# A change to a kernel

A Trainium2 kernel in raw Bass. Each change is traced through the code before it is run; then its result is given, and at the end why.

## The inputs

From the reference program:

~~~python
D_MODEL = 1024
BATCH = 1
SEQ = 512
DEPTH = 1
EPS = 1e-6
GLA_HEADS = 4
GLA_DK = 64
GLA_DV = 128
GLA_GATE_RANK = 16
GLA_TAU = 16.0
GLA_CHUNK = 64
DSA_HEADS = 8
DSA_Q_RANK = 256
DSA_KV_RANK = 128
DSA_HEAD_DIM = 64
DSA_V_DIM = 64
IDX_HEADS = 8
IDX_DIM = 32
DSA_TOPK_MAX = 256
Q_BLOCK = 128
MLSTM_HEADS = 4
MLSTM_DQK = 64
MLSTM_DV = 128
MLSTM_CONV = 4
MLSTM_CHUNK = 64
N_EXPERTS = 64
TOP_K = 6
N_GROUPS = 8
TOPK_GROUPS = 4
EXPERT_FF = 256
SHARED_FF = 256
ROUTED_SCALE = 2.5
TOKEN_BLOCK = 128
GLA_QK = GLA_HEADS * GLA_DK
GLA_V = GLA_HEADS * GLA_DV
DSA_V = DSA_HEADS * DSA_V_DIM
MLSTM_QK = MLSTM_HEADS * MLSTM_DQK
MLSTM_V = MLSTM_HEADS * MLSTM_DV
IN_SIZES = (GLA_QK, GLA_QK, GLA_V, GLA_V, GLA_GATE_RANK,
            DSA_Q_RANK, DSA_KV_RANK, IDX_DIM, IDX_HEADS,
            MLSTM_QK, MLSTM_QK, MLSTM_V, MLSTM_HEADS, MLSTM_HEADS, MLSTM_V,
            3 * D_MODEL)
N_IN = sum(IN_SIZES)
kernel_name = 'hybrid_gla_dsa_mlstm_moe'
~~~

The reference program's inputs, by name, type and shape:

~~~text
x: float32 [1, 512, 1024]
c: float32 [1, 1024]
ada_w: float32 [1, 1024, 6144]
ada_b: float32 [1, 6144]
norm_mix: float32 [1, 1024]
norm_ffn: float32 [1, 1024]
w_in: float32 [1, 1024, 6592]
gla_w_a2: float32 [1, 16, 256]
gla_b_a: float32 [1, 256]
gla_norm: float32 [1, 512]
dsa_norm_q: float32 [1, 256]
dsa_norm_kv: float32 [1, 128]
dsa_w_uq: float32 [1, 256, 8, 64]
dsa_w_uk: float32 [1, 128, 8, 64]
dsa_w_uv: float32 [1, 128, 8, 64]
dsa_w_qi: float32 [1, 256, 8, 32]
mlstm_conv: float32 [1, 4, 512]
mlstm_b_i: float32 [1, 4]
mlstm_b_f: float32 [1, 4]
mlstm_norm: float32 [1, 512]
w_up_a: float32 [1, 512, 1024]
w_up_b: float32 [1, 512, 1024]
w_up_c: float32 [1, 512, 1024]
w_o: float32 [1, 1024, 1024]
router_w: float32 [1, 1024, 64]
router_bias: float32 [1, 64]
exp_w_gate: float32 [1, 64, 1024, 256]
exp_w_up: float32 [1, 64, 1024, 256]
exp_w_down: float32 [1, 64, 256, 1024]
sh_w_gate: float32 [1, 1024, 256]
sh_w_up: float32 [1, 1024, 256]
sh_w_down: float32 [1, 256, 1024]
norm_final: float32 [1024]
~~~

## The kernel

This version passes the check below. Parts that the changes do not touch are left out, as marked.

~~~python
from contextlib import ExitStack
import numpy as np
import concourse.bass as bass
from concourse import mybir
F32 = mybir.dt.float32
F32R = mybir.dt.float32r
I32 = mybir.dt.int32
U32 = mybir.dt.uint32
ALU = mybir.AluOpType
ACT = mybir.ActivationFunctionType
AX = mybir.AxisListType.X
P = 128
BANKS = 8
EPS = 1e-6
NEG_MASK = -1e30
NEG_FUTURE = -1e38
NEG_TAKEN = -3e38
IN_SIZES = dict(qa=256, ka=256, va=512, ga=512, a_lr=16, cq=256, ckv=128, k_idx=32, w_idx=8,
                qc=256, kc=256, vc=512, ic=4, fc=4, oc=512, gates=3072)
COL = {}
_at = 0
for _n, _w in IN_SIZES.items():
    COL[_n] = _at
    _at += _w
def tile_cols(i, n=P):
    return slice(i * n, (i + 1) * n)
def merge_steps():
    return [(m, b) for m in range(0, 8, 2) for b in range(3)]
def wo_order():
    return [(i, q) for q in range(2) for i in range(4)] + [(i, q) for i in range(4) for q in (2, 3)]
def product_order():
# ... lines 32 to 83 left out
    out += [("sg0", "sg_ready", 1), ("su0", "actS_ready", 1)]
    out += [("tot", "tot_read", 1), ("sg1", "sg_ready", 2), ("ue", "ue_ready", 1), ("uc", "uc_ready", 1)]
    out += [(f"pos{i}", "slot_done", i + 1) for i in range(4)]
    out += [("lists", "lists_ready", 1), ("su1", "actS_ready", 2)]
    out += [(f"sd{i}{n}", "sd_read", 2 * i + n + 1) for i in range(4) for n in range(2)]
    return out
def hybrid_kernel(nc, a, out):
    T, D = a["x"].shape[1:]
    TT, KT = T // P, D // P
    E = a["router_w"].shape[2]
    FF = a["exp_w_gate"].shape[3]
    TOPK, GROUPS, TOPG = 6, 8, 4
    KEYS = T // 4
    UNITS = E + T * TOPK // P
# ... lines 98 to 102 left out
    with ctx:
        sems = {}
        def sem(name):
            if name not in sems:
                sems[name] = ctx.enter_context(nc.semaphore(name))
            return sems[name]
        def sb(name, shape, dt=F32):
            return ctx.enter_context(nc.sbuf_tensor(name, shape, dt))
        def sb_two(name, shape):
            with nc.sbuf_tensor(name, shape, F32) as plain:
                pass
            parts = sb(name + "_parts", shape, F32R)
            return plain, parts
        bank = [ctx.enter_context(nc.psum_tensor(f"bank{i}", [P, 512], F32)) for i in range(BANKS)]
# ... lines 117 to 120 left out
        RING = 3
        ring, ringp = sb_two("ring", [P, 2 * RING, 2048])
        arena, arenap = sb_two("arena", [P, 22528])
        ident = sb("ident", [P, P])
        ones = sb("ones", [P, P])
        causal = sb("causal", [P, P])
        before = sb("before", [P, P])
        future = sb("future", [P, P], I32)
        negc = sb("negc", [P, P])
        small = sb("small", [P, T])
# ... lines 131 to 143 left out
            def __init__(self, tensor, start=0, end=None):
                self.t, self.at, self.end = tensor, start, end
            def take(self, *shape, dt=F32, parts=P):
                n = int(np.prod(shape))
                assert self.end is None or self.at + n <= self.end, (self.at, n, self.end)
                v = self.t[0:parts, self.at:self.at + n]
                if dt not in (F32, F32R):
                    v = v.bitcast(dt)
                self.at += n
                if len(shape) == 2:
                    v = v.rearrange("p (a b) -> p a b", a=shape[0])
                elif len(shape) == 3:
                    v = v.rearrange("p (a b c) -> p a b c", a=shape[0], b=shape[1])
                elif len(shape) == 4:
                    v = v.rearrange("p (a b c d) -> p a b c d", a=shape[0], b=shape[1], c=shape[2])
                return v
        END = 22528
# ... lines 161 to 170 left out
        S = ra.take(2, TT, 2, P)
# ... lines 172 to 190 left out
        W = [rc.take(T) for _ in range(2)]
        SW = rc.take(TT, T)
# ... lines 193 to 207 left out
        rl = [rb1.take(T) for _ in range(2)]
        I_s = rb1.take(T)
        selm = craw[:, 0, :].bitcast(I32)
        wi0 = sb("wi0", [8, T])
        top8 = sb("top8", [P, 8])
        rb2 = Region(arena, rb.at, END)
        Pn, PT, olT = rb2.take(8, T), rb2.take(TT, T), rb2.take(8, T)
        L = [rb2.take(T) for _ in range(2)]
        nmax, psum = sb("nmax", [P, 8]), sb("psum", [P, 8])
        modB = arena[:, 18432:22528].rearrange("p (a b) -> p a b", a=4)
# ... lines 218 to 221 left out
        rm.at = 6144
# ... lines 223 to 236 left out
        for b in (1, 0):
            w_at[b] = rw_.at
            rw_.at += 6144
        def pieces(t, at):
            return [t[:, at + 2048 * k:at + 2048 * k + 2048] for k in range(3)]
        w_raw = [pieces(ringf, w_at[b]) for b in range(2)]
        w_lo = [pieces(ringp[:].rearrange("p s n -> p (s n)"), w_at[b]) for b in range(2)]
        w_hi = [pieces(arenap, 6144 * b) for b in range(2)]
        re.at = 12288
        nfin = re.take(D)
# ... lines 247 to 269 left out
        wk = sb("wk", [P, TT, 8])
        slotf, sloti = sb("slotf", [P, TOPK]), sb("sloti", [P, 3, TOPK], I32)
        placef = sb("placef", [P, 2, TOPK])
        row1 = sb("row1", [P, TT, TOPK])
        LISTS = UNITS + 2
        toks, rows_y, absent = (sb(n, [P, LISTS], I32) for n in ("toks", "rows_y", "absent"))
        is_row = [arena[:, at:at + TOPK * P].rearrange("p (k r) -> p k r", k=TOPK) for at in (14336, 15104)]
        is_unit = [v.rearrange("p (k u) -> p k u", k=TOPK)
                   for v in (arena[:, 13312:13312 + TOPK * LISTS], rr.take(TOPK * LISTS))]
        ucolf = sb("ucolf", [E, 1])
# ... lines 280 to 286 left out
        row_of = [sb(f"row_of{b}", [P, 1], I32) for b in range(2)]
        eall = sb("eall", [P, TT, 8])
        sgS = [oT[1][:, 2 + m, :] for m in range(2)]
        rs = Region(arena, 16384, 18432)
        actS, wtmp2 = rs.take(2, T), rs.take(T)
        yk = [arena[:, 6144 * b:6144 * b + 6144].rearrange("p (k n) -> p k n", k=TOPK) for b in range(2)]
        routed = [hT[:, 2 * b:2 * b + 2, :].rearrange("p a b -> p (a b)") for b in range(2)]
        sq_out = ring[:, 0:1, 0:D].rearrange("p a b -> p (a b)")
        h_dram = nc.dram_tensor("h_dram", [T, D], F32).ap()
        y_dram = nc.dram_tensor("y_dram", [T * TOPK, D], F32).ap()
# ... lines 297 to 299 left out
        splits = []
        def slot_view(n, off, *shape, t=ring, at=0):
            v = t[:, at + n % RING, off:off + int(np.prod(shape))]
            return v.rearrange("p (a b) -> p a b", a=shape[0])
        def load(name, parts, last, split=True):
            n = len(loads)
            loads.append((name, [(slot_view(n, off, *shape), src) for off, shape, src in parts], last))
            if split:
                splits.append(name)
        def load_cols(name, c, last, n=256):
            load(name, [(0, (8, n), w_in[:, :, c:c + n])], last)
        def load_cond(c):
            for h in range(2):
                load(f"adr{c}{h}", [(0, (4, 512), ada[:, 4 * h:4 * h + 4, 2048 + 512 * c:2560 + 512 * c])],
                     ("further_ready", 1 + 2 * c + h), split=False)
# ... lines 315 to 339 left out
        load("w_rt", [(0, (8, E), a["router_w"][0].rearrange("(p j) e -> p j e", j=8))], "rt3", split=False)
        load("w_shg", [(0, (8, 256), a["sh_w_gate"][0].rearrange("(p j) f -> p j f", j=8))], "sg1", split=False)
        load("w_shu", [(0, (8, 256), a["sh_w_up"][0].rearrange("(p j) f -> p j f", j=8))], "su1", split=False)
        load("w_shd", [(0, (2, D), a["sh_w_down"][0].rearrange("(p m) n -> p m n", m=2))], "sd31", split=False)
        load_at = {name: n for n, (name, _, _) in enumerate(loads)}
        landed = {}
        count = [0] * RING
        for n, (name, parts, _) in enumerate(loads):
            count[n % RING] += 16 * len(parts)
            landed[name] = (n % RING, count[n % RING])
        def loaded(eng, name):
            s, v = landed[name]
            eng.wait_ge(sem(f"ring_loaded{s}"), v)
        def ring_view(name, off, *shape):
            return slot_view(load_at[name], off, *shape)
        def hi_view(name, *shape):
            return slot_view(load_at[name], 0, *shape, t=ringp, at=RING)
        def lo_view(name, *shape):
            return slot_view(load_at[name], 0, *shape, t=ringp)
        def size_of(name):
            return int(np.prod(loads[load_at[name]][1][0][0].shape[1:]))
        def split_wait(eng, name, part):
            eng.wait_ge(sem(part), splits.index(name) + 1)
        def done(eng, name):
            n = number[name]
            eng.wait_ge(sem("products_done"), n + 1)
            return bank[n % BANKS]
# ... lines 367 to 376 left out
        GAPS = {"a_lr": 0, "w_idx": 32, "ic": 64, "fc": 96}
        SMALL_CLEARED, CONSTS_READY, A_CLEARED, C_CLEARED, B_CLEARED = range(1, 6)
# ... lines 379 to 382 left out
        NCONST = [0]
        @block.sync
        def _(sp):
            def const(dst, src):
                sp.dma_start(dst, src).then_inc(sem("consts_loaded"), 16)
                NCONST[0] += 16
            for name, n in (("down_used", 1), ("y_read", 2)):
                sp.sem_inc(sem(name), n)
            def rows(v, n):
                return v.rearrange("(r p) -> r p", p=P)[0:n]
# ... lines 393 to 415 left out
            def ring_load(n):
                name, parts, last = loads[n]
                if n >= RING:
                    last = loads[n - RING][2]
                    if isinstance(last, str):
                        sp.wait_ge(sem("products_done"), number[last] + 1)
                    else:
                        sp.wait_ge(sem(last[0]), last[1])
                for dst, src in parts:
                    sp.dma_start(dst, src).then_inc(sem(f"ring_loaded{n % RING}"), 16)
# ... lines 426 to 438 left out
                                 ).then_inc(sem("extra_loaded"), 16)
# ... lines 440 to 446 left out
                sp.dma_start(h_dram[P * i:P * i + P, :], h2[:, i, :]).then_inc(sem("h_stored"), 16)
            sp.wait_ge(sem("h_stored"), 16 * TT)
# ... lines 449 to 452 left out
            def load_piece(e, b, k):
                if k < 2:
                    dst = w_raw[b][k].rearrange("p (g j f) -> p g j f", g=2, j=4)
                    for g, w in enumerate(("exp_w_gate", "exp_w_up")):
                        src = a[w][0][bass.ds(e, 1)].rearrange("e (p j) f -> (e p) j f", j=8)[:, 4 * k:4 * k + 4, :]
                        sp.dma_start(dst[:, g, :, :], src).then_inc(sem(f"w_loaded{b}{k}"), 16)
                else:
                    src = a["exp_w_down"][0][bass.ds(e, 1)].rearrange("e (p m) n -> (e p) m n", m=2)
                    sp.dma_start(w_raw[b][2].rearrange("p (m n) -> p m n", m=2), src).then_inc(sem(f"w_loaded{b}2"), 16)
            def expert(u):
                return sp.value_load(uexp[0:1, bass.ds(u, 1)], min_val=0, max_val=E - 1)
# ... lines 464 to 470 left out
            with sp.Fori(0, more) as i:
                for b in range(2):
                    u = 2 * i + b
                    e = expert(u + 2)
                    for k in range(2):
                        sp.wait_ge(sem("gu_used"), 2 * u + k + 1)
                        load_piece(e, b, k)
                    e = expert(u + 1)
                    sp.wait_ge(sem("down_used"), u + 1)
                    load_piece(e, 1 - b, 2)
            e = expert(2 * more + 1)
            sp.wait_ge(sem("down_used"), 2 * more + 1)
            load_piece(e, 1, 2)
            for b in range(2):
                sp.wait_ge(sem(f"y_stored{b}"), 16 * more + 32)
            for i in range(TT):
                if i >= 2:
                    sp.wait_ge(sem("yk_used"), (TOPK - 1) * (i - 1))
                rows_ = y_dram.rearrange("(k t) n -> t k n", k=TOPK)[P * i:P * (i + 1)]
                for h in range(2):
                    k = slice(3 * h, 3 * h + 3)
                    sp.dma_start(yk[i % 2][:, k, :], rows_[:, k, :]).then_inc(sem(f"yk_loaded{i % 2}{h}"), 16)
            for i in range(TT):
                sp.wait_ge(sem("out_ready"), i + 1)
# ... lines 495 to 497 left out
        def _(pool):
            g = nc.gpsimd
            chain = [0]
            def link(ins):
                chain[0] += 1
                ins.then_inc(sem("pool_chain"), 1)
                pool.wait_ge(sem("pool_chain"), chain[0])
            g.memset(wsm, 0.0).then_inc(sem("cleared"), 1)
            g.memset(epsc[:], EPS)
# ... lines 507 to 527 left out
            def further_condition(c):
                for h in range(2):
                    loaded(pool, f"adr{c}{h}")
                    w = ring_view(f"adr{c}{h}", 0, 4, 512)
                    weights = cs[:, 4 * h:4 * h + 4].rearrange("p (j o) -> p j o", o=1).to_broadcast([P, 4, 512])
                    link(g.tensor_tensor(w, w, weights, ALU.mult))
                    link(g.tensor_tensor(w[:, 0:2, :], w[:, 0:2, :], w[:, 2:4, :], ALU.add))
                    if h == 0:
                        ins = g.tensor_tensor(cond[c], w[:, 0, :], w[:, 1, :], ALU.add)
                    else:
                        link(g.tensor_tensor(w[:, 0, :], w[:, 0, :], w[:, 1, :], ALU.add))
                        ins = g.tensor_tensor(cond[c], cond[c], w[:, 0, :], ALU.add)
                    ins.then_inc(sem("further_ready"), 1)
                    pool.wait_ge(sem("further_ready"), 2 * c + h + 1)
            pool.wait_ge(sem("hT_ready"), 8)
            pool.wait_ge(sem("small_ready"), 1)
            for t in (qE[0], qE[1], kE[0], kE[1], qcz[0], qcz[1], S):
                ins = g.memset(t, 0.0)
            ins.then_inc(sem("cleared"), 1)
            pool.wait_ge(sem("cs_ready"), 1)
            for c in range(3):
                further_condition(c)
            pool.wait_ge(sem("oTA_ready"), 4)
            pool.wait_ge(sem("mb_ready"), 3)
            g.memset(raw, 0.0)
            g.memset(ones4, 1.0)
# ... lines 554 to 556 left out
            for c in range(3, 6):
                further_condition(c)
            pool.wait_ge(sem("oTC_ready"), 4)
            g.iota(distv, pattern=[[1, 896]], base=-384, channel_multiplier=-1,
                   allow_small_or_imprecise_dtypes=True)
            g.memset(Dm, NEG_MASK).then_inc(sem("cleared"), 1)
            for c in range(6, 8):
                further_condition(c)
            pool.wait_ge(sem("x2_ready"), 4)
            pool.wait_ge(sem("lists_ready"), 1)
            for b in range(2):
                g.memset(row_of[b][:, :], T * TOPK)
                ins = g.memset(xg[b], 0.0)
            link(ins)
            pool.wait_ge(sem("h_stored"), 16 * TT)
            pool.wait_ge(sem("table_ready"), 1)
            more = pool.value_load(npair[0:1, 0:1], min_val=1, max_val=UNITS // 2 - 1)
            def gather(b):
                pool.sem_inc(sem("gathers_begun"), 1)
                g.indirect_dma_start(out=xg[b], out_offset=None, in_=h_dram[:, :],
                                     in_offset=bass.IndirectOffsetOnAxis(ap=tok_of[b][:, 0:1], axis=0),
                                     bounds_check=T - 1, oob_is_err=False).then_inc(sem(f"xg_loaded{b}"), 16)
            for b in range(2):
                g.indirect_dma_start(out=y_dram[:, :], out_offset=bass.IndirectOffsetOnAxis(ap=row_of[b][:, 0:1], axis=0),
                                     in_=xg[b], in_offset=None, bounds_check=T * TOPK - 1, oob_is_err=False
                                     ).then_inc(sem(f"y_stored{b}"), 16)
            def copy_list(dst, lists, u, n):
                g.tensor_copy(dst[:, :], lists[:, bass.ds(u, 1)]).then_inc(sem("list_copied"), 1)
                pool.wait_ge(sem("list_copied"), n)
            for b in range(2):
                copy_list(tok_of[b], toks, b, b + 1)
                gather(b)
            def scatter(b, u, stored, n):
                pool.wait_ge(sem(f"y_stored{b}"), stored)
                copy_list(row_of[b], rows_y, u, n)
                pool.wait_ge(sem("y_read"), 2 * u + 4)
                pool.sem_inc(sem("gathers_begun"), 1)
                g.indirect_dma_start(out=y_dram[:, :], out_offset=bass.IndirectOffsetOnAxis(ap=row_of[b][:, 0:1], axis=0),
                                     in_=ys[b], in_offset=None, bounds_check=T * TOPK - 1, oob_is_err=False
                                     ).then_inc(sem(f"y_stored{b}"), 16)
            pool.wait_ge(sem("turned"), 2)
            copy_list(tok_of[0], toks, 2, 3)
            gather(0)
            with pool.Fori(0, more) as i:
                for b in range(2):
                    u = 2 * i + b
                    pool.wait_ge(sem("turned"), 2 * u + 4)
                    copy_list(tok_of[1 - b], toks, u + 3, 4 * i + 2 * b + 4)
                    gather(1 - b)
                    scatter(b, u, 16 * i + 16, 4 * i + 2 * b + 5)
            for b in range(2):
                scatter(b, 2 * more + b, 16 * more + 16, 4 * more + 4 + b)
            pool.wait_ge(sem("xg_loaded0"), 16 * more + 32)
        @block.tensor
        def _(pe):
            mm = nc.tensor.matmul
            nxt = [0]
            def begin(name):
                n = nxt[0]
                assert products[n][0] == name, (products[n][0], name)
                nxt[0] += 1
                if n >= BANKS:
                    _, s, v = products[n - BANKS]
                    pe.wait_ge(sem(s), v)
                return bank[n % BANKS]
            def end(ins):
                ins.then_inc(sem("products_done"), 1)
# ... lines 624 to 627 left out
            def column_sums(name, c, sums):
                b = begin(name)
                pe.wait_ge(sem("cond_ready" if c < 4 else "further_ready"), 2 * (c % 4 if c < 4 else c - 4) + 2)
                for m in range(4):
                    ins = mm(b[:, m:m + 1], sums[:, tile_cols(m)], ones[:, 0:1], start=True, stop=True)
                end(ins)
# ... lines 634 to 654 left out
            def project(name, piece, m, hi=None, lo=None):
                b = begin(name)
                if piece:
                    n = size_of(piece) // 8
                    hi, lo = hi_view(piece, 8, n), lo_view(piece, 8, n)
                def tokens(j):
                    if name == "small":
                        pe.wait_ge(sem("hT_lo_ready"), j + 1)
                    return hT_hi[:, j, :], hT_lo[:, j, :]
                triple(b[:, :], 8, lambda j: (hi[:, j, tile_cols(m)], lo[:, j, tile_cols(m)]), tokens, name=piece)
            def project_rows(name, piece, i):
                b = begin(name)
                hi, lo = hi_view(piece, 8, 256), lo_view(piece, 8, 256)
                triple(b[:, 0:256], 8, lambda j: (hi[:, j, :], lo[:, j, :]),
                       lambda j: (hT_hi[:, j, tile_cols(i)], hT_lo[:, j, tile_cols(i)]), False, piece)
# ... lines 670 to 745 left out
            def mean_square(h):
                pe.wait_ge(sem("squares_ready"), h + 5)
                b = begin(f"msC{h}")
                end(mm(b[:, :], ones[:, :], sqC, start=True, stop=True))
# ... lines 750 to 790 left out
            pe.wait_ge(sem("extra_loaded"), 64)
# ... lines 792 to 857 left out
            for n, (m, br) in enumerate(merge_steps()):
# ... lines 859 to 866 left out
                if n < 8:
                    b = begin(f"mr{n}")
                    pe.wait_ge(sem("diag_ready"), n + 1)
                    end(mm(b[:, :], ones[:, :], cond_merge[n % 2], start=True, stop=True))
            pe.wait_ge(sem("mT_lo_ready"), 8)
# ... lines 872 to 891 left out
            loaded(pe, "w_shg")
            loaded(pe, "w_shu")
            wg, wu = ring_view("w_shg", 0, 8, 256), ring_view("w_shu", 0, 8, 256)
            def shared_up(name, w, m):
                b = begin(name)
                for j in range(8):
                    ins = mm(b[:, :], w[:, j, :].rearrange("p (f m) -> p m f", m=2)[:, m, :], hT[:, j, :],
                             start=(j == 0), stop=(j == 7))
                end(ins)
            shared_up("sg0", wg, 0)
            shared_up("su0", wu, 0)
            pe.wait_ge(sem("mall_ready"), TT)
# ... lines 904 to 918 left out
                    ins = mm(b[:, 0:E], before[:, :] if q == i else ones[:, :], mall[:, q, :],
                             start=(q == 0), stop=(q == i))
                end(ins)
            b = begin("lists")
            for i in range(TT):
                pe.wait_ge(sem("place_ready"), i + 1)
                for k in range(TOPK):
                    ins = mm(b[:, 0:LISTS], is_row[i % 2][:, k, :], is_unit[i % 2][:, k, :], start=(i == 0 and k == 0),
                             stop=(i == TT - 1 and k == TOPK - 1))
                ins.then_inc(sem("place_used"), 1) if i < TT - 1 else end(ins)
            shared_up("su1", wu, 1)
            loaded(pe, "w_shd")
            wd = ring_view("w_shd", 0, 2, D)
            pe.wait_ge(sem("actS_ready"), 2)
            for i in range(TT):
                for n in range(2):
                    b = begin(f"sd{i}{n}")
                    for m in range(2):
                        ins = mm(b[:, :], actS[:, m, tile_cols(i)], wd[:, m, 512 * n:512 * n + 512],
                                 start=(m == 0), stop=(m == 1))
                    end(ins)
            assert nxt[0] == len(products)
            for _, s, v in products[-BANKS:]:
                pe.wait_ge(sem(s), v)
            pe.wait_ge(sem("table_ready"), 1)
            more = pe.value_load(npair[0:1, 0:1], min_val=1, max_val=UNITS // 2 - 1)
            def turn(c, half):
                rows = xg[c].rearrange("t (p j) -> t j p", j=8)
                for q in range(4):
                    ins = nc.tensor.transpose(bank[half][:, tile_cols(q)], rows[:, 4 * half + q, :], ident[:, :])
                ins.then_inc(sem("turned"), 1)
            def gate_up(v, c):
                out_gu = bank[2 + c][:, :].rearrange("p (g f) -> p g f", g=2)
                for k in range(2):
# ... lines 953 to 961 left out
                    for j in range(4):
                        ins = mm(out_gu, xe_hi[c][:, tile_cols(4 * k + j)], lo[:, :, j, :], start=False,
                                 stop=(k == 1 and j == 3))
                    ins.then_inc(sem("gu_used"), 1)
            def act_turn(v, c):
                pe.wait_ge(sem("acte_ready"), v + 1)
                rows = acte[c].rearrange("t (p m) -> t m p", m=2)
                for m in range(2):
                    ins = nc.tensor.transpose(bank[6][:, tile_cols(m)], rows[:, m, :], ident[:, :])
                ins.then_inc(sem("acte_turned"), 1)
            def down(u, b):
                hi, lo = (w[b][2].rearrange("p (m n) -> p m n", m=2) for w in (w_hi, w_lo))
                pe.wait_ge(sem("ae_hi_ready"), u + 1)
                pe.wait_ge(sem("ae_lo_ready"), u + 1)
                pe.wait_ge(sem("down_hi_ready"), u + 1)
                pe.wait_ge(sem("down_lo_ready"), u + 1)
                pe.wait_ge(sem("y_read"), 2 * u + 2)
                for n in range(2):
                    terms = [(t[b][:, m, :], w[:, m, 512 * n:512 * n + 512]) for m in range(2)
                             for t, w in ((ae_hi, hi), (ae_lo, hi), (ae_hi, lo))]
                    for q, (s_, w) in enumerate(terms):
                        ins = mm(bank[4 + n][:, :], s_, w, start=(q == 0), stop=(q == 5))
                    ins.then_inc(sem("down_used" if n else "y_begun"), 1)
# ... lines 985 to 1002 left out
            down(2 * more, 0)
            act_turn(2 * more + 1, 1)
            down(2 * more + 1, 1)
        @block.scalar
        def _(act):
            A = nc.scalar.activation
            chain = [0]
            def link(ins):
                chain[0] += 1
                ins.then_inc(sem("act_chain"), 1)
                act.wait_ge(sem("act_chain"), chain[0])
# ... lines 1014 to 1017 left out
            for i in range(TT):
                link(A(junk, x[:, i, :], ACT.Square, accum_out=stat[:, i:i + 1]))
            A(stat[:, 4:8], stat[:, 0:4], ACT.Sqrt, scale=1.0 / D, bias=epsc[:, 0:1]).then_inc(sem("rms_ready"), 1)
            act.wait_ge(sem("rstd_ready"), 1)
            for i in range(TT):
                A(xn[:, i, :], x[:, i, :], ACT.Copy, scale=stat[:, 8 + i:9 + i]).then_inc(sem("xn_ready"), 1)
            def split_hi(name):
                loaded(act, name)
                n = size_of(name)
                A(hi_view(name, 1, n), ring_view(name, 0, 1, n), ACT.Copy).then_inc(sem("hi_split"), 1)
            act.wait_ge(sem("consts_loaded"), NCONST[0])
            A(wsm_hi, wsm, ACT.Copy).then_inc(sem("few_hi_ready"), 1)
            for name in ("w_qa", "w_ka", "w_va0"):
                split_hi(name)
# ... lines 1032 to 1103 left out
            def root_c(h):
                b = done(act, f"msC{h}")
                if h:
                    act.wait_ge(sem("oTC_ready"), h)
                A(rsC, b[:, :], ACT.Sqrt, scale=1.0 / P, bias=epsc[:, 0:1]).then_inc(sem("root_ready"), 1)
# ... lines 1109 to 1207 left out
            for m in range(2):
                b = done(act, f"sg{m}")
                A(sgS[m], b[:, :], ACT.Silu).then_inc(sem("sg_ready"), 1)
            act.wait_ge(sem("table_ready"), 1)
            more = act.value_load(npair[0:1, 0:1], min_val=1, max_val=UNITS // 2 - 1)
            def weights_hi(n, c, k):
                act.wait_ge(sem(f"w_loaded{c}{k}"), n)
                A(w_hi[c][k], w_raw[c][k], ACT.Copy).then_inc(sem("gu_hi_ready" if k < 2 else "down_hi_ready"), 1)
            def turned(v, c):
                for half in range(2):
                    act.wait_ge(sem("turned"), 2 * v + half + 1)
                    A(xe_hi[c][:, 512 * half:512 * half + 512], bank[half][:, :], ACT.Copy).then_inc(sem("xe_hi_ready"), 1)
            def gated(v, c):
                act.wait_ge(sem("gu_used"), 2 * v + 2)
                A(sge[c], bank[2 + c][:, 0:FF], ACT.Silu).then_inc(sem("sge_ready"), 1)
            def act_turned(u, b):
                act.wait_ge(sem("acte_turned"), u + 1)
                A(ae_hi[b], bank[6][:, 0:FF].rearrange("p (m t) -> p m t", m=2), ACT.Copy
                  ).then_inc(sem("ae_hi_ready"), 1)
            def store_y(u, b, stored):
                act.wait_ge(sem(f"y_stored{b}"), stored)
                for n in range(2):
                    if n:
                        act.wait_ge(sem("down_used"), u + 2)
                    else:
                        act.wait_ge(sem("y_begun"), u + 1)
                    A(ys[b][:, 512 * n:512 * n + 512], bank[4 + n][:, :], ACT.Copy).then_inc(sem("y_read"), 1)
            for k in range(2):
                weights_hi(32, 0, k)
            act.wait_ge(sem("x_added"), 8)
            turned(0, 0)
            weights_hi(32, 1, 0)
            gated(0, 0)
# ... lines 1241 to 1256 left out
            act_turned(2 * more + 1, 1)
            weights_hi(16 * more + 16, 1, 2)
            store_y(2 * more + 1, 1, 16 * more + 16)
            def first_choice(i):
                act.wait_ge(sem(f"yk_loaded{i % 2}0"), 16 * (i // 2 + 1))
                if i >= 2:
                    act.wait_ge(sem("x4_ready"), i - 1)
                A(routed[i % 2], yk[i % 2][:, 0, :], ACT.Copy, scale=wk[:, i, 0:1]).then_inc(sem("first_ready"), 1)
            first_choice(0)
            for i in range(TT):
                if i < TT - 1:
                    first_choice(i + 1)
                act.wait_ge(sem("x4_ready"), i + 1)
                link(A(sq_out, x[:, i, :], ACT.Square, accum_out=stat[:, i:i + 1]))
                A(stat[:, 4 + i:5 + i], stat[:, i:i + 1], ACT.Sqrt, scale=1.0 / D, bias=epsc[:, 0:1]).then_inc(sem("rms_ready"), 1)
        @block.vector
        def _(dve):
            v = nc.vector
            chain = [0]
            def link(ins):
                chain[0] += 1
                ins.then_inc(sem("dve_chain"), 1)
                dve.wait_ge(sem("dve_chain"), chain[0])
# ... lines 1280 to 1311 left out
            def further_columns(c):
                b = done(dve, f"mb{c}")
                v.tensor_copy(modcol[:, 4 * c:4 * c + 4], b[:, 0:4]).then_inc(sem("mb_ready"), 1)
            def split_lo(name):
                n = size_of(name)
                split_wait(dve, name, "hi_split")
                v.tensor_tensor(lo_view(name, 1, n), ring_view(name, 0, 1, n), hi_view(name, 1, n).bitcast(F32),
                                ALU.subtract).then_inc(sem("lo_split"), 1)
# ... lines 1320 to 1378 left out
            def level_arg(l):
                h = (P // 2) >> l
                cv = cum.rearrange("p f t -> p (f t)").rearrange("p (n b) -> p n b", b=2 * h)
                av = arg[l % 2].rearrange("p f t -> p (f t)").rearrange("p (n b) -> p n b", b=2 * h)
                ref = cv[:, :, h - 1:h].to_broadcast([P, 1024 // (2 * h), h])
                if l == 0:
                    dve.wait_ge(sem("kdE_ready"), 1)
                v.tensor_tensor(av[:, :, 0:h], ref, cv[:, :, 0:h], ALU.subtract)
                v.tensor_tensor(av[:, :, h:2 * h], cv[:, :, h:2 * h], ref, ALU.subtract).then_inc(sem("arg_ready"), 1)
            def level_mul(l):
                h = (P // 2) >> l
                dve.wait_ge(sem("E_ready"), l + 1)
                if l >= 2:
                    dve.wait_ge(sem("products_done"), number[f"scA{l - 2}3"] + 1)
                def halves(t):
                    return t.rearrange("p f t -> p (f t)").rearrange("p (n b) -> p n b", b=2 * h)
                v.tensor_tensor(halves(kE[l % 2])[:, :, 0:h], halves(kT)[:, :, 0:h], halves(decay)[:, :, 0:h], ALU.mult)
                v.tensor_tensor(halves(qE[l % 2])[:, :, h:2 * h], halves(qT)[:, :, h:2 * h],
                                halves(decay)[:, :, h:2 * h], ALU.mult).then_inc(sem("level_ready"), 1)
            def level_merge(l):
                m = level_mask[:, l:l + 1, :].to_broadcast([P, 4, P])
                for g in range(4):
                    b = done(dve, f"scA{l}{g}")
                    if l:
                        dve.wait_ge(sem("intra_done"), 4 * (l - 1) + g + 1)
                    tp = g % 2
                    v.copy_predicated(S[:, g // 2, 2 * tp:2 * tp + 2, :, :].rearrange("p i f t -> p (i f) t"), m,
                                      b[:, :].rearrange("p (n t) -> p n t", t=P)).then_inc(sem("intra_done"), 1)
# ... lines 1407 to 1484 left out
            def latent(n):
                b = done(dve, f"cl{n}")
                v.tensor_copy(craw[:, n, :], b[:, :]).then_inc(sem("craw_ready"), 1)
            def finish_c(h):
                dve.wait_ge(sem("root_ready"), h + 5)
                link(v.reciprocal(hD, rsC))
                link(v.scalar_tensor_tensor(out=hD, in0=hC, scalar=par[:, 33 + h:34 + h], in1=hD, op0=ALU.mult,
                                            op1=ALU.mult))
                dve.wait_ge(sem("outgate_ready"), h + 5)
                v.tensor_tensor(oT[2][:, h, :], hD, soc[:, h, :], ALU.mult).then_inc(sem("oTC_ready"), 1)
                dve.wait_ge(sem("oTC_ready"), h + 1)
            for h in range(4):
                def arg_c(j):
                    n = 4 * h + j
                    bm = done(dve, f"bm{h}")
                    if n >= 2:
                        dve.wait_ge(sem("W_ready"), n - 1)
                    v.tensor_scalar(argC[n % 2][:, 0:T - P * j], bm[:, P * j:T], ucol[:, j, h:h + 1], 0.0,
                                    ALU.subtract, ALU.max).then_inc(sem("argC_ready"), 1)
# ... lines 1504 to 1551 left out
            for i in range(1, TT):
                N = P * (i + 1)
# ... lines 1554 to 1574 left out
            for n in range(-1, 8):
# ... lines 1576 to 1583 left out
                if n < 7:
                    i, g = divmod(n + 1, 2)
                    N = P * (i + 1)
# ... lines 1587 to 1606 left out
            def diagonals(c):
                cols_ = modcol[:, 4 * c:4 * c + 4].rearrange("p (m o) -> p m o", o=1).to_broadcast([P, 4, P])
                if c >= 2:
                    done(dve, f"mr{c - 2}")
                v.tensor_tensor(cond_merge[c % 2].rearrange("p (m t) -> p m t", m=4),
                                ident[:, :].rearrange("p (o t) -> p o t", o=1).to_broadcast([P, 4, P]), cols_,
                                ALU.mult).then_inc(sem("diag_ready"), 1)
# ... lines 1614 to 1645 left out
                    dve.wait_ge(sem("extra_loaded"), 96)
# ... lines 1647 to 1717 left out
            def shared_act(m):
                dve.wait_ge(sem("sg_ready"), m + 1)
                b = done(dve, f"su{m}")
                v.tensor_tensor(actS[:, m, :], b[:, :], sgS[m], ALU.mult).then_inc(sem("actS_ready"), 1)
            shared_act(0)
            b = done(dve, "tot")
            link(v.tensor_scalar(ntile, b[:, 0:E], 0.0, None, ALU.is_gt))
# ... lines 1725 to 1732 left out
            link(v.tensor_tensor(base, uend, ntile, ALU.subtract))
            v.tensor_scalar(base, base, float(P), None, ALU.mult).then_inc(sem("uend_ready"), 1)
            dve.wait_ge(sem("uend_ready"), 1)
            b = done(dve, "ue")
            v.tensor_copy(ucolf[:, :], b[0:E, 0:1]).then_inc(sem("ue_ready"), 1)
            dve.wait_ge(sem("ue_ready"), 1)
            v.tensor_scalar(ucmp[:, :], iota_u, ucolf[:, 0:1], None, ALU.is_ge).then_inc(sem("ucmp_ready"), 1)
            b = done(dve, "uc")
            v.tensor_scalar(uexp[:, :], b[0:1, 0:96], float(E - 1), None, ALU.min).then_inc(sem("uc_ready"), 1)
            link(v.tensor_scalar(npf[:, :], iota_e[0:1], 2.0, uend[0:1, E - 1:E], ALU.mult, ALU.is_lt))
            link(v.tensor_reduce(npg[:, :], npf[:, :], AX, ALU.add))
            v.tensor_scalar(npair[:, :], npg[:, :], -1.0, None, ALU.add).then_inc(sem("table_ready"), 1)
            for i in range(TT):
                b = done(dve, f"pos{i}")
# ... lines 1747 to 1755 left out
                def spread(v_, n):
                    return v_.rearrange("p (k o) -> p k o", o=1).to_broadcast([P, TOPK, n])
# ... lines 1758 to 1770 left out
            link(v.tensor_scalar(toks[:, :], rows_y[:, :], T - 1, None, ALU.bitwise_and))
            v.tensor_tensor(toks[:, :], toks[:, :], absent[:, :], ALU.add).then_inc(sem("lists_ready"), 1)
            shared_act(1)
            def weights_lo(u, c, k):
                if k < 2:
                    dve.wait_ge(sem("gu_hi_ready"), 2 * u + k + 1)
                else:
                    dve.wait_ge(sem("down_hi_ready"), u + 1)
                v.tensor_tensor(w_lo[c][k], w_raw[c][k], w_hi[c][k].bitcast(F32), ALU.subtract
                                ).then_inc(sem("gu_lo_ready" if k < 2 else "down_lo_ready"), 1)
            for k in range(2):
                weights_lo(0, 0, k)
            for i in range(TT):
                for n in range(2):
                    b = done(dve, f"sd{i}{n}")
                    v.tensor_tensor(wtmp2, b[:, :], modB[:, 3, 512 * n:512 * n + 512], ALU.mult).then_inc(sem("sd_read"), 1)
                    dve.wait_ge(sem("sd_read"), 2 * i + n + 1)
                    dst = x[:, i, 512 * n:512 * n + 512]
                    v.tensor_tensor(dst, dst, wtmp2, ALU.add).then_inc(sem("x_added"), 1)
                    dve.wait_ge(sem("x_added"), 2 * i + n + 1)
            dve.wait_ge(sem("table_ready"), 1)
            dve.wait_ge(sem("x_added"), 8)
            more = dve.value_load(npair[0:1, 0:1], min_val=1, max_val=UNITS // 2 - 1)
            def turned(u, c):
                for half in range(2):
                    dve.wait_ge(sem("xe_hi_ready"), 2 * u + half + 1)
                    s_ = slice(512 * half, 512 * half + 512)
                    v.tensor_tensor(xe_lo[c][:, s_], bank[half][:, :], xe_hi[c][:, s_].bitcast(F32), ALU.subtract
                                    ).then_inc(sem("xe_lo_ready"), 1)
            def gated(u, c):
                dve.wait_ge(sem("sge_ready"), u + 1)
                v.tensor_tensor(acte[c], bank[2 + c][:, FF:2 * FF], sge[c], ALU.mult).then_inc(sem("acte_ready"), 1)
            def act_turned(u, b):
                dve.wait_ge(sem("ae_hi_ready"), u + 1)
                v.tensor_tensor(ae_lo[b], bank[6][:, 0:FF].rearrange("p (m t) -> p m t", m=2), ae_hi[b].bitcast(F32),
                                ALU.subtract).then_inc(sem("ae_lo_ready"), 1)
# ... lines 1807 to 1824 left out
            weights_lo(2 * more + 1, 1, 2)
            dve.wait_ge(sem("extra_loaded"), 112)
            def final_norm(i):
                dve.wait_ge(sem("rms_ready"), i + 6)
                link(v.reciprocal(stat[:, 4 + i:5 + i], stat[:, 4 + i:5 + i]))
                v.scalar_tensor_tensor(out=x[:, i, :], in0=x[:, i, :], scalar=stat[:, 4 + i:5 + i], in1=nfin,
                                       op0=ALU.mult, op1=ALU.mult).then_inc(sem("out_ready"), 1)
            n = 0
            for i in range(TT):
                r_ = routed[i % 2]
                dve.wait_ge(sem("first_ready"), i + 1)
                for k in range(1, TOPK):
                    n += 1
                    dve.wait_ge(sem(f"yk_loaded{i % 2}{k // 3}"), 16 * (i // 2 + 1))
                    v.scalar_tensor_tensor(out=r_, in0=yk[i % 2][:, k, :], scalar=wk[:, i, k:k + 1], in1=r_,
                                           op0=ALU.mult, op1=ALU.add).then_inc(sem("yk_used"), 1)
                    dve.wait_ge(sem("yk_used"), n)
                link(v.tensor_tensor(r_, r_, modB[:, 3, :], ALU.mult))
                v.tensor_tensor(x[:, i, :], x[:, i, :], r_, ALU.add).then_inc(sem("x4_ready"), 1)
                dve.wait_ge(sem("x4_ready"), i + 1)
                if i:
                    final_norm(i - 1)
            final_norm(TT - 1)
_INS = ['x', 'c', 'ada_w', 'ada_b', 'norm_mix', 'norm_ffn', 'w_in', 'gla_w_a2', 'gla_b_a', 'gla_norm',
# ... lines 1849 to 1851 left out
def kernel(**inputs):
# ... lines 1853 to 1858 left out
    for name in _INS:
        v = _np.ascontiguousarray(inputs[name])
        arrays[f"in_{name}"] = v
        aps[name] = nc.dram_tensor(f"in_{name}", v.shape, _mybir.dt.from_np(v.dtype), kind="ExternalInput").ap()
    shape = inputs["x"].shape
    out = nc.dram_tensor("out_0", shape, _mybir.dt.float32, kind="ExternalOutput").ap()
# ... lines 1865 to 1868 left out
~~~

## The check

Each version is built for the chip and then run in the instruction-level simulator with its race detector on. The run must end, and the outputs must be finite and agree with the reference within bounds. A version can fail by a data race, a semaphore race, a deadlock, NaN or inf, wrong values, a read of memory that it has not written, or a refusal by the build. The simulator fills memory that was never written with NaN and refuses most reads of bytes that still belong to an earlier tile. The race detector takes semaphore waits and drains, with what follows from them, as order. Queue order serves between TensorE's matmuls and transposes, except in the row-tile case below; on another engine it does not order a compute instruction's write after an earlier compute instruction's read, whatever the distance. It also counts as data races, when nothing orders them, two engines on one PSUM bank and 32-partition quadrant, reads included; two matmuls from different row tiles of one tiling mode into one bank and quadrant; and two Pool instructions in which different Q7 cores both read or both write the same 16 partitions, the cores being counted from each operand's start partition. A wait on an engine's compute instruction covers its earlier compute instructions. Most reads of SBUF or PSUM bytes last written under another tensor's name are refused, padding included.

## Change 1, to the kernel above

~~~diff
--- before.py
+++ after.py
@@ -84,8 +84,7 @@
     out += [("sg0", "sg_ready", 1), ("su0", "actS_ready", 1)]
     out += [("tot", "tot_read", 1), ("sg1", "sg_ready", 2), ("ue", "ue_ready", 1), ("uc", "uc_ready", 1)]
     out += [(f"pos{i}", "slot_done", i + 1) for i in range(4)]
-    out += [("lists", "lists_ready", 1), ("su1", "actS_ready", 2)]
-    out += [(f"sd{i}{n}", "sd_read", 2 * i + n + 1) for i in range(4) for n in range(2)]
+    out += [("su1", "actS_ready", 2), ("lists", "lists_ready", 1)]
     return out
 def hybrid_kernel(nc, a, out):
     T, D = a["x"].shape[1:]
@@ -208,7 +207,8 @@
         rl = [rb1.take(T) for _ in range(2)]
         I_s = rb1.take(T)
         selm = craw[:, 0, :].bitcast(I32)
-        wi0 = sb("wi0", [8, T])
+        wi0_all = sb("wi0", [P, T])
+        wi0 = wi0_all[0:8, :]
         top8 = sb("top8", [P, 8])
         rb2 = Region(arena, rb.at, END)
         Pn, PT, olT = rb2.take(8, T), rb2.take(TT, T), rb2.take(8, T)
@@ -240,6 +240,8 @@
         def pieces(t, at):
             return [t[:, at + 2048 * k:at + 2048 * k + 2048] for k in range(3)]
         w_raw = [pieces(ringf, w_at[b]) for b in range(2)]
+        w_shd = w_raw[0][0].rearrange("p (m n) -> p m n", m=2)
+        diag = w_raw[0][1].rearrange("p (i k t) -> p i k t", i=TT, t=P)
         w_lo = [pieces(ringp[:].rearrange("p s n -> p (s n)"), w_at[b]) for b in range(2)]
         w_hi = [pieces(arenap, 6144 * b) for b in range(2)]
         re.at = 12288
@@ -273,7 +275,7 @@
         row1 = sb("row1", [P, TT, TOPK])
         LISTS = UNITS + 2
         toks, rows_y, absent = (sb(n, [P, LISTS], I32) for n in ("toks", "rows_y", "absent"))
-        is_row = [arena[:, at:at + TOPK * P].rearrange("p (k r) -> p k r", k=TOPK) for at in (14336, 15104)]
+        is_row = [arena[:, at:at + TOPK * P].rearrange("p (k r) -> p k r", k=TOPK) for at in (16384, 17152)]
         is_unit = [v.rearrange("p (k u) -> p k u", k=TOPK)
                    for v in (arena[:, 13312:13312 + TOPK * LISTS], rr.take(TOPK * LISTS))]
         ucolf = sb("ucolf", [E, 1])
@@ -287,8 +289,7 @@
         row_of = [sb(f"row_of{b}", [P, 1], I32) for b in range(2)]
         eall = sb("eall", [P, TT, 8])
         sgS = [oT[1][:, 2 + m, :] for m in range(2)]
-        rs = Region(arena, 16384, 18432)
-        actS, wtmp2 = rs.take(2, T), rs.take(T)
+        actS = [small, wi0_all]
         yk = [arena[:, 6144 * b:6144 * b + 6144].rearrange("p (k n) -> p k n", k=TOPK) for b in range(2)]
         routed = [hT[:, 2 * b:2 * b + 2, :].rearrange("p a b -> p (a b)") for b in range(2)]
         sq_out = ring[:, 0:1, 0:D].rearrange("p a b -> p (a b)")
@@ -340,7 +341,6 @@
         load("w_rt", [(0, (8, E), a["router_w"][0].rearrange("(p j) e -> p j e", j=8))], "rt3", split=False)
         load("w_shg", [(0, (8, 256), a["sh_w_gate"][0].rearrange("(p j) f -> p j f", j=8))], "sg1", split=False)
         load("w_shu", [(0, (8, 256), a["sh_w_up"][0].rearrange("(p j) f -> p j f", j=8))], "su1", split=False)
-        load("w_shd", [(0, (2, D), a["sh_w_down"][0].rearrange("(p m) n -> p m n", m=2))], "sd31", split=False)
         load_at = {name: n for n, (name, _, _) in enumerate(loads)}
         landed = {}
         count = [0] * RING
@@ -481,11 +481,14 @@
             e = expert(2 * more + 1)
             sp.wait_ge(sem("down_used"), 2 * more + 1)
             load_piece(e, 1, 2)
+            sp.wait_ge(sem("gu_used"), 4 * more + 1)
+            sp.dma_start(w_shd, a["sh_w_down"][0].rearrange("(p m) n -> p m n", m=2)).then_inc(sem("extra_loaded"), 16)
             for b in range(2):
                 sp.wait_ge(sem(f"y_stored{b}"), 16 * more + 32)
             for i in range(TT):
                 if i >= 2:
-                    sp.wait_ge(sem("yk_used"), (TOPK - 1) * (i - 1))
+                    sp.wait_ge(sem("yk_used"), 4 * (i - 1))
+                    sp.wait_ge(sem("sum_ready"), i - 1)
                 rows_ = y_dram.rearrange("(k t) n -> t k n", k=TOPK)[P * i:P * (i + 1)]
                 for h in range(2):
                     k = slice(3 * h, 3 * h + 3)
@@ -563,12 +566,10 @@
             for c in range(6, 8):
                 further_condition(c)
             pool.wait_ge(sem("x2_ready"), 4)
-            pool.wait_ge(sem("lists_ready"), 1)
             for b in range(2):
                 g.memset(row_of[b][:, :], T * TOPK)
                 ins = g.memset(xg[b], 0.0)
             link(ins)
-            pool.wait_ge(sem("h_stored"), 16 * TT)
             pool.wait_ge(sem("table_ready"), 1)
             more = pool.value_load(npair[0:1, 0:1], min_val=1, max_val=UNITS // 2 - 1)
             def gather(b):
@@ -583,6 +584,8 @@
             def copy_list(dst, lists, u, n):
                 g.tensor_copy(dst[:, :], lists[:, bass.ds(u, 1)]).then_inc(sem("list_copied"), 1)
                 pool.wait_ge(sem("list_copied"), n)
+            pool.wait_ge(sem("h_stored"), 16 * TT)
+            pool.wait_ge(sem("lists_ready"), 1)
             for b in range(2):
                 copy_list(tok_of[b], toks, b, b + 1)
                 gather(b)
@@ -892,12 +895,13 @@
             loaded(pe, "w_shg")
             loaded(pe, "w_shu")
             wg, wu = ring_view("w_shg", 0, 8, 256), ring_view("w_shu", 0, 8, 256)
-            def shared_up(name, w, m):
-                b = begin(name)
-                for j in range(8):
+            def shared_part(b, w, m, j0, j1):
+                for j in range(j0, j1):
                     ins = mm(b[:, :], w[:, j, :].rearrange("p (f m) -> p m f", m=2)[:, m, :], hT[:, j, :],
                              start=(j == 0), stop=(j == 7))
-                end(ins)
+                return ins
+            def shared_up(name, w, m):
+                end(shared_part(begin(name), w, m, 0, 8))
             shared_up("sg0", wg, 0)
             shared_up("su0", wu, 0)
             pe.wait_ge(sem("mall_ready"), TT)
@@ -919,24 +923,17 @@
                     ins = mm(b[:, 0:E], before[:, :] if q == i else ones[:, :], mall[:, q, :],
                              start=(q == 0), stop=(q == i))
                 end(ins)
+            bs = begin("su1")
             b = begin("lists")
             for i in range(TT):
+                ins = shared_part(bs, wu, 1, 2 * i, 2 * i + 2)
+                if i == TT - 1:
+                    end(ins)
                 pe.wait_ge(sem("place_ready"), i + 1)
                 for k in range(TOPK):
                     ins = mm(b[:, 0:LISTS], is_row[i % 2][:, k, :], is_unit[i % 2][:, k, :], start=(i == 0 and k == 0),
                              stop=(i == TT - 1 and k == TOPK - 1))
                 ins.then_inc(sem("place_used"), 1) if i < TT - 1 else end(ins)
-            shared_up("su1", wu, 1)
-            loaded(pe, "w_shd")
-            wd = ring_view("w_shd", 0, 2, D)
-            pe.wait_ge(sem("actS_ready"), 2)
-            for i in range(TT):
-                for n in range(2):
-                    b = begin(f"sd{i}{n}")
-                    for m in range(2):
-                        ins = mm(b[:, :], actS[:, m, tile_cols(i)], wd[:, m, 512 * n:512 * n + 512],
-                                 start=(m == 0), stop=(m == 1))
-                    end(ins)
             assert nxt[0] == len(products)
             for _, s, v in products[-BANKS:]:
                 pe.wait_ge(sem(s), v)
@@ -1003,6 +1000,24 @@
             down(2 * more, 0)
             act_turn(2 * more + 1, 1)
             down(2 * more + 1, 1)
+            def shared_down(i):
+                for n in range(2):
+                    for m in range(2):
+                        mm(bank[2 * i + n][:, :], actS[m][:, tile_cols(i)], w_shd[:, m, 512 * n:512 * n + 512],
+                           start=(m == 0), stop=False)
+            pe.wait_ge(sem("extra_loaded"), 128)
+            for i in (0, 1, 3):
+                shared_down(i)
+            pe.wait_ge(sem("y_read"), 4 * more + 6)
+            shared_down(2)
+            for i in range(TT):
+                pe.wait_ge(sem("diag_ready"), 3 * i + 3)
+                pe.wait_ge(sem(f"yk_loaded{i % 2}0"), 16 * (i // 2 + 1))
+                for n in range(2):
+                    for k in range(3):
+                        ins = mm(bank[2 * i + n][:, :], diag[:, i, k, :], yk[i % 2][:, k, 512 * n:512 * n + 512],
+                                 start=False, stop=(k == 2))
+                ins.then_inc(sem("sum_ready"), 1)
         @block.scalar
         def _(act):
             A = nc.scalar.activation
@@ -1234,7 +1249,7 @@
                     A(ys[b][:, 512 * n:512 * n + 512], bank[4 + n][:, :], ACT.Copy).then_inc(sem("y_read"), 1)
             for k in range(2):
                 weights_hi(32, 0, k)
-            act.wait_ge(sem("x_added"), 8)
+            act.wait_ge(sem("actS_ready"), 2)
             turned(0, 0)
             weights_hi(32, 1, 0)
             gated(0, 0)
@@ -1257,15 +1272,7 @@
             act_turned(2 * more + 1, 1)
             weights_hi(16 * more + 16, 1, 2)
             store_y(2 * more + 1, 1, 16 * more + 16)
-            def first_choice(i):
-                act.wait_ge(sem(f"yk_loaded{i % 2}0"), 16 * (i // 2 + 1))
-                if i >= 2:
-                    act.wait_ge(sem("x4_ready"), i - 1)
-                A(routed[i % 2], yk[i % 2][:, 0, :], ACT.Copy, scale=wk[:, i, 0:1]).then_inc(sem("first_ready"), 1)
-            first_choice(0)
-            for i in range(TT):
-                if i < TT - 1:
-                    first_choice(i + 1)
+            for i in range(TT):
                 act.wait_ge(sem("x4_ready"), i + 1)
                 link(A(sq_out, x[:, i, :], ACT.Square, accum_out=stat[:, i:i + 1]))
                 A(stat[:, 4 + i:5 + i], stat[:, i:i + 1], ACT.Sqrt, scale=1.0 / D, bias=epsc[:, 0:1]).then_inc(sem("rms_ready"), 1)
@@ -1718,7 +1725,7 @@
             def shared_act(m):
                 dve.wait_ge(sem("sg_ready"), m + 1)
                 b = done(dve, f"su{m}")
-                v.tensor_tensor(actS[:, m, :], b[:, :], sgS[m], ALU.mult).then_inc(sem("actS_ready"), 1)
+                v.tensor_tensor(actS[m][:, :], b[:, :], sgS[m], ALU.mult).then_inc(sem("actS_ready"), 1)
             shared_act(0)
             b = done(dve, "tot")
             link(v.tensor_scalar(ntile, b[:, 0:E], 0.0, None, ALU.is_gt))
@@ -1780,16 +1787,7 @@
                                 ).then_inc(sem("gu_lo_ready" if k < 2 else "down_lo_ready"), 1)
             for k in range(2):
                 weights_lo(0, 0, k)
-            for i in range(TT):
-                for n in range(2):
-                    b = done(dve, f"sd{i}{n}")
-                    v.tensor_tensor(wtmp2, b[:, :], modB[:, 3, 512 * n:512 * n + 512], ALU.mult).then_inc(sem("sd_read"), 1)
-                    dve.wait_ge(sem("sd_read"), 2 * i + n + 1)
-                    dst = x[:, i, 512 * n:512 * n + 512]
-                    v.tensor_tensor(dst, dst, wtmp2, ALU.add).then_inc(sem("x_added"), 1)
-                    dve.wait_ge(sem("x_added"), 2 * i + n + 1)
             dve.wait_ge(sem("table_ready"), 1)
-            dve.wait_ge(sem("x_added"), 8)
             more = dve.value_load(npair[0:1, 0:1], min_val=1, max_val=UNITS // 2 - 1)
             def turned(u, c):
                 for half in range(2):
@@ -1829,13 +1827,24 @@
                 link(v.reciprocal(stat[:, 4 + i:5 + i], stat[:, 4 + i:5 + i]))
                 v.scalar_tensor_tensor(out=x[:, i, :], in0=x[:, i, :], scalar=stat[:, 4 + i:5 + i], in1=nfin,
                                        op0=ALU.mult, op1=ALU.mult).then_inc(sem("out_ready"), 1)
+            dve.wait_ge(sem("gu_used"), 4 * more + 2)
+            for i in range(TT):
+                for k in range(3):
+                    v.tensor_scalar(diag[:, i, k, :], ident[:, :], wk[:, i, k:k + 1], None, ALU.mult
+                                    ).then_inc(sem("diag_ready"), 1)
             n = 0
             for i in range(TT):
                 r_ = routed[i % 2]
-                dve.wait_ge(sem("first_ready"), i + 1)
-                for k in range(1, TOPK):
+                dve.wait_ge(sem("sum_ready"), i + 1)
+                dve.wait_ge(sem(f"yk_loaded{i % 2}1"), 16 * (i // 2 + 1))
+                for h in range(2):
+                    s_ = slice(512 * h, 512 * h + 512)
                     n += 1
-                    dve.wait_ge(sem(f"yk_loaded{i % 2}{k // 3}"), 16 * (i // 2 + 1))
+                    v.scalar_tensor_tensor(out=r_[:, s_], in0=yk[i % 2][:, 3, s_], scalar=wk[:, i, 3:4],
+                                           in1=bank[2 * i + h][:, :], op0=ALU.mult, op1=ALU.add).then_inc(sem("yk_used"), 1)
+                dve.wait_ge(sem("yk_used"), n)
+                for k in range(4, TOPK):
+                    n += 1
                     v.scalar_tensor_tensor(out=r_, in0=yk[i % 2][:, k, :], scalar=wk[:, i, k:k + 1], in1=r_,
                                            op0=ALU.mult, op1=ALU.add).then_inc(sem("yk_used"), 1)
                     dve.wait_ge(sem("yk_used"), n)
~~~

### Trace

1. The hunks, in order.
 - Products: "su1" moves before "lists"; the sd products go.
 - `wi0` becomes rows 0:8 of `wi0_all`, [128, 512].
 - `w_shd` and `diag` are new views of `w_raw[0][0]` and `w_raw[0][1]`, under the name ring.
 - `is_row` moves to arena 16384 and 17152; `actS` becomes `[small, wi0_all]`; `wtmp2` goes.
 - The ring load of w_shd goes.
 - SP: a late DMA of w_shd on `extra_loaded`; new waits on `yk_used` and `sum_ready`.
 - Pool: the `lists_ready` and `h_stored` waits move below the memsets and the first scatters.
 - PE: `shared_part` interleaves su1 with lists; the tail adds `shared_down` and diag matmuls into all eight banks.
 - ACT: waits on `actS_ready`; `first_choice` goes.
 - DVE: the sd loop goes; diag is built on `diag_ready`; the final sum starts from PSUM.

2. Do su1 and lists keep their numbers? `begin("su1")`, then `begin("lists")`, matches the list. su1 ends inside trip i=3, after j=6 and 7, before the last lists matmul, so `products_done` counts su1 first. DVE reads lists, then runs `shared_act(1)`. It fills `place_ready` without needing su1, and PE needs only `place_ready` within the loop. No cycle appears, and the two groups have different banks.

3. Geometry. `w_shd` is 2048 = 2×1024 elements. `diag` is 2048 = 4×4×128, of which k 0..2 is used. `is_row` ends at 17152+768 = 17920, below `modB` at 18432, in space that actS and wtmp2 held. `wi0` spends no new bytes, since a tensor of 8 partitions already reserved them on all 128. LISTS is 64+24+2 = 90, so `is_unit[0]` ends at 13852. Where `xg` lies is left out, so the earlier memset cannot be placed exactly.

4. Are the banks free at the tail? Banks 2 and 3 are read by `gated`; `act_turn` waits `acte_ready`, v+1, which follows both reads. Bank 6 is read by both `act_turned`; `down` waits `ae_hi_ready` and `ae_lo_ready`. Bank 7 is covered by the wait over `products[-BANKS:]`. Banks 4 and 5: `y_read` starts at 2 and gains 2 for each of 2*more+2 units, giving 4*more+6, exactly the wait before `shared_down(2)`. Banks 0 and 1 rest on waits in `gate_up`, partly left out.

5. May SP overwrite `w_raw[0][0]`? The last unit on buffer 0 is 2*more. `gu_used` gains two per unit, so its k=0 matmuls bring 4*more+1, the value awaited. ACT's and DVE's reads of the raw bytes precede those matmuls. DVE waits 4*more+2 before writing `diag`, which covers k=1. `sq_out` lies at ring 0..1023; its overlap depends on `rw_`, whose start is left out, but two 6144-element buffers fill the 12288 elements, and taking b=1 first puts buffer 0 in the upper half.

6. Does `extra_loaded` stay unambiguous? DVE waits 112 for the older loads, while the new DMA can add 16 once SP has passed its `down_used` and `gu_used` waits, before DVE passes that wait. If the seventh load were still in flight, the new one's partial counts could fill 112; the Trainium skill's DMA page warns of two in-flight DMAs on one semaphore. Whether some wait orders the seventh load earlier is in left-out lines. This remains possible, not certain. PE's 128 needs all eight.

7. The yk reuse. For i=2 SP waits `yk_used` ≥ 4 and `sum_ready` ≥ 1. DVE increments `yk_used` twice for k=3, then for k=4 and k=5: four per trip. PE's reads of k 0..2 for i=0 end at `sum_ready` 1. For i=3 the values are 8 and 2. Both engines' reads are covered, and both yk halves have their own semaphores.

8. The final sum's operands. `scalar_tensor_tensor` takes yk from SBUF, a [P,1] scalar and one PSUM tensor, within the one-PSUM-input rule. `sum_ready` ≥ i+1 precedes the read of banks 2i and 2i+1. PE then writes other banks, so no bank conflict. The two halves of `r_` are awaited through n before k=4 reads them. The arithmetic agrees: shared plus routed, times `modB[:, 3, :]`, added to x.

9. Does PE wait for `diag`? The writer is DVE: `v.tensor_scalar(diag[:, i, k, :], ident[:, :], wk[:, i, k:k + 1], None, ALU.mult).then_inc(sem("diag_ready"), 1)`, twelve increments. The reader first does `pe.wait_ge(sem("diag_ready"), 3 * i + 3)`. Starting from zero, trips would ask for 3, 6, 9 and 12, three tiles each, which fits. Does it start from zero? `sem(name)` returns one cached semaphore per name, and `diagonals(c)` already ends in `.then_inc(sem("diag_ready"), 1)`.

10. Its earlier value: in the merge PE runs `if n < 8:` with `pe.wait_ge(sem("diag_ready"), n + 1)`, up to 8. For PE to have got past the merge, the semaphore stands at no less than 8. No clear of it is printed. So trip i=0 asks 3 and i=1 asks 6: both are met by merge increments. Trip i=2 asks 9, met by the first new tile, `diag[:, 0, 0, :]`; i=3 asks 12, met by the fourth, `diag[:, 1, 0, :]`.

11. Does another wait order the tiles before PE? PE's neighbours are `extra_loaded` 128 (SP's DMA), `y_read` 4*more+6 (ACT) and `yk_loaded` (SP, after `y_stored` from Pool, after `y_read`). The last DVE signals in those chains are `acte_ready`, `ae_lo_ready` and `down_lo_ready`. DVE issues the diag writes after `weights_lo(2 * more + 1, 1, 2)` and its 112 wait, so a wait on those earlier signals covers none of them. `yk_used` and `sum_ready` come later and run the other way. Thus `mm(..., diag[:, 0, k, :], ...)` reads bytes of `w_raw[0][1]` that DVE writes, with no order between them; likewise for i=1, and most tiles of i=2 and 3.

12. What shows first? DVE can begin the tiles once it is past `weights_lo(2 * more + 1, 1, 2)` and the waits behind it, long before the yk loads land, so values may come out right in time. The missing order is there on every schedule, and the detector counts order, not timing. Reading the old low parts under the parts name would need DVE to be late.

13. Weighing: the `diag` access is an unordered write and read for certain, through a semaphore name already at 8. The `extra_loaded` overlap is only possible from the printed lines. The forecast is a data race on `diag` between VectorE and TensorE.

Verdict before the run: it fails with a data race (chance of passing: 4 in 100).

### Result

The version failed with a data race.

~~~text
RaceCondition: Single-core race (core 0)
READ(ring) without proper synchronization with prior op WRITE(ring) which is DVE instruction #1245, but this READ is only synchronized with DVE instructions through #1244.
Prior Instruction I-7485 : DVE TensorScalarPtr wait:S[gu_used]>=R[DVE_tmp_7482] out=[dt.float32@ring_set+8192:[[12288, 128], [1, 128]]] in=[dt.float32@ident_set:[[128, 128], [1, 128]], dt.float32@wk_set:[[32, 128], [1, 1]]] op0=AluOpType.mult reverse0=False op1=AluOpType.bypass reverse1=False apply_transpose=False is_tensor_scalar_addr=False is_scalar_tensor_tensor=False is_tensor_tensor_scan=False negate_second_output=False  update:S[diag_ready]++1
Current Instruction I-4683 :  PE Matmult wait:S[yk_loaded00]>=16 out=[dt.float32@bank0_set:[[512, 128], [1, 512]]] in=[dt.float32@arena_set:[[22528, 128], [1, 512]], dt.float32@ring_set+8192:[[12288, 128], [1, 128]]] start_tensor_calc=False stop_tensor_calc=False tile_size=(128, 128) tile_position=(0, 0) 
~~~

## Trying a fix

Steps 9 to 11 found it: DVE #1245 (I-7485, ring+8192) writes diag[:, 0, 0, :], and PE's I-4683 into bank0 follows only #1244. diag_ready needs a fresh count; step 6's shared extra_loaded is likely the same slip, so w_shd gets its own semaphore too.

~~~diff
--- before.py
+++ after.py
@@ -483,5 +483,5 @@
             load_piece(e, 1, 2)
             sp.wait_ge(sem("gu_used"), 4 * more + 1)
-            sp.dma_start(w_shd, a["sh_w_down"][0].rearrange("(p m) n -> p m n", m=2)).then_inc(sem("extra_loaded"), 16)
+            sp.dma_start(w_shd, a["sh_w_down"][0].rearrange("(p m) n -> p m n", m=2)).then_inc(sem("w_shd_loaded"), 16)
             for b in range(2):
                 sp.wait_ge(sem(f"y_stored{b}"), 16 * more + 32)
@@ -1006,5 +1006,5 @@
                         mm(bank[2 * i + n][:, :], actS[m][:, tile_cols(i)], w_shd[:, m, 512 * n:512 * n + 512],
                            start=(m == 0), stop=False)
-            pe.wait_ge(sem("extra_loaded"), 128)
+            pe.wait_ge(sem("w_shd_loaded"), 16)
             for i in (0, 1, 3):
                 shared_down(i)
@@ -1012,5 +1012,5 @@
             shared_down(2)
             for i in range(TT):
-                pe.wait_ge(sem("diag_ready"), 3 * i + 3)
+                pe.wait_ge(sem("wk_diag_ready"), 3 * i + 3)
                 pe.wait_ge(sem(f"yk_loaded{i % 2}0"), 16 * (i // 2 + 1))
                 for n in range(2):
@@ -1832,5 +1832,5 @@
                 for k in range(3):
                     v.tensor_scalar(diag[:, i, k, :], ident[:, :], wk[:, i, k:k + 1], None, ALU.mult
-                                    ).then_inc(sem("diag_ready"), 1)
+                                    ).then_inc(sem("wk_diag_ready"), 1)
             n = 0
             for i in range(TT):
~~~

The fresh count starts at zero, so 3, 6, 9 and 12 cover each trip's three tiles. The w_shd wait of 16 belongs to one DMA alone. With `sum_ready`, three names have come in where `first_ready`, `sd_read` and `x_added` went out, so the semaphore total should hold. DVE never waits on PE between its 4 * more + 2 wait and the tiles, so no cycle appears. What remains is a later fault in the final sum that this one hid. Chance of passing: 86 in 100.

The patched version passed the check.

The run confirms that a fresh count orders the `diag` tiles before TensorE; it was not run on a chip. The patch cures the fault and gives up no part of the change, at the cost of two semaphores. The `w_shd` hunk rests on a guess: whether the seventh `extra_loaded` load is ordered earlier lies in left-out lines. Its need is not proven. No other printed place calls for mending.

## Why change 1 failed

The deciding rule comes from the check and from how a count works: a wait for at least a value orders only the increments that the value proves complete. A value that an earlier phase has already brought the count to proves nothing about new work.

Before the change there were no `diag` tiles. In the printed lines only the merge used this semaphore, and ACT's `first_choice` made the first product, which DVE awaited on `first_ready`.

A chip would be exposed too: the Trainium skill's page on the architecture says that engines synchronize only through semaphores. A late VectorE would let TensorE multiply by bytes that are not yet the tiles. How likely that is was not run.

The trace in hindsight. Steps 9 and 10 decided it. Step 11 holds for i=0 and i=1, but is false in "most tiles of i=2 and 3" and, for those two trips, in saying that `yk_used` runs "the other way"; of `sum_ready`, which PE raises, that is true. For i=2 SP waits `yk_used` at 4, which DVE raises after all twelve tiles, and PE waits for that load; i=3 follows in the same way. So six tiles, those of i=0 and i=1, are unordered.

The exact tiles that step 10 names for 9 and 12 assume eight merge increments; the calls are left out. On step 6's doubt about `extra_loaded`: the patched version separates the two counts, and no run reported a fault there. Step 4 left banks 0 and 1 open.

To carry over. When a change adds a producer and waiter under a semaphore name, search for earlier increments of that name. If there are any and no other wait orders the new work, either start the new counts from the value it already holds or give the pair a name of its own.
